# A change to a kernel

A Trainium2 kernel in raw Bass. Each change is traced through the code before it is run; then its result is given, and at the end why.

## The inputs

From the reference program:

~~~python
D_MODEL = 2048
BATCH = 1
SEQ = 256
DEPTH = 1
D_SSD = 2048
SSD_HEAD_DIM = 64
SSD_HEADS = D_SSD // SSD_HEAD_DIM
SSD_GROUPS = 4
SSD_STATE = 128
CONV_K = 5
CONV_CH = D_SSD + 2 * SSD_GROUPS * SSD_STATE
CHUNK = 128
ATT_HEADS = 16
ATT_HEAD_DIM = 64
ATT_V_DIM = 2 * ATT_HEAD_DIM
Q_COLS = 2 * ATT_HEADS * ATT_HEAD_DIM
V_COLS = ATT_HEADS * ATT_V_DIM
Q_BLOCK = 128
ROPE_THETA = 10000.0
N_BRANCHES = 2
IN_SPLITS = (D_SSD, CONV_CH, 2 * SSD_HEADS, Q_COLS, Q_COLS, V_COLS, N_BRANCHES * D_MODEL)
IN_COLS = sum(IN_SPLITS)
SPLIT_POINTS = [int(s) for s in np.cumsum(IN_SPLITS)[:-1]]
PEER_HEADS = 8
PEER_NKEYS = 128
PEER_EXPERTS = PEER_NKEYS * PEER_NKEYS
PEER_KEY_DIM = 256
PEER_HALF = PEER_KEY_DIM // 2
PEER_TOPK = 16
TOK_BLOCK = 128
PLE_DIM = 256
EPS = 1e-6
kernel_name = 'hybrid_ssd_diffattn_peer_block'
~~~

The reference program's inputs, by name, type and shape:

~~~text
x: float32 [1, 256, 2048]
p: float32 [1, 1, 256, 256]
positions: int32 [1, 256]
norm1_g: float32 [1, 2048]
w_in: float32 [1, 2048, 15424]
conv_w: float32 [1, 5, 3072]
conv_b: float32 [1, 3072]
a_log_f: float32 [1, 32]
a_log_b: float32 [1, 32]
dt_bias_f: float32 [1, 32]
dt_bias_b: float32 [1, 32]
d_skip: float32 [1, 32]
ssd_norm_g: float32 [1, 2048]
q_norm_g: float32 [1, 64]
k_norm_g: float32 [1, 64]
lam_q1: float32 [1, 64]
lam_k1: float32 [1, 64]
lam_q2: float32 [1, 64]
lam_k2: float32 [1, 64]
subln_g: float32 [1, 128]
w_ssd_br: float32 [1, 2048, 2048]
w_att_br: float32 [1, 2048, 2048]
w_out: float32 [1, 2048, 2048]
norm2_g: float32 [1, 2048]
peer_wq: float32 [1, 2048, 2048]
peer_keys: float32 [1, 8, 2, 128, 128]
peer_u: float32 [1, 16384, 2048]
peer_v: float32 [1, 16384, 2048]
norm3_g: float32 [1, 2048]
ple_gate_w: float32 [1, 2048, 2048]
ple_up_w: float32 [1, 256, 2048]
~~~

## The kernel

This version passes the check below. Parts that the changes do not touch are left out, as marked.

~~~python
from contextlib import ExitStack
import concourse.bass as bass
import numpy as np
from concourse import mybir
F32 = mybir.dt.float32
F32R = mybir.dt.float32r
I32 = mybir.dt.int32
U32 = mybir.dt.uint32
ALU = mybir.AluOpType
ACT = mybir.ActivationFunctionType
AX = mybir.AxisListType
P = 128
D = 2048
TT = 2
S = TT * P
KC = D // P
# ... lines 17 to 21 left out
EXPERT_HEADS, NKEYS, TOPK = 8, 128, 16
PICKS = EXPERT_HEADS * TOPK
# ... lines 24 to 27 left out
LOWEST = -3.0e38
SLOTS = 8
NB = 512
PIECE = 2 * NB
RING = 4
AHEAD = 2
STAGES = [("xbc", 6), ("q", 4), ("k", 4), ("v", 4), ("z", 4), ("gates", 8),
          ("ssd_out", 4), ("att_out", 4), ("w_out", 4), ("peer_q", 4), ("ple_gate", 4)]
FIRST = {}
_n = 0
for _name, _k in STAGES:
    FIRST[_name] = _n
# ... lines 40 to 42 left out
XT_0 = 57
SSD_0, SSD_STEP = 62, 10
NORM_0, NORM_STEP = 82, 4
ATT_0, ATT_STEP = 150, 4
# ... lines 47 to 52 stand in the diff
COLS = CB + XBC
R_DTB, R_ALOG, R_DSKIP, R_QG, R_KG, R_LAM, R_INV = 0, 64, 128, 160, 224, 288, 544
ROWS = 576
class Steps:
    def __init__(self, eng, sem):
        self.eng, self.sem, self.n = eng, sem, 0
    def mark(self, ins):
        ins.then_inc(self.sem, 1)
        self.n = self.n + 1
    def wait(self):
        self.eng.wait_ge(self.sem, self.n)
def turn_step(s, late):
    for k, first in TURNS.items():
        m = s - late - 8 * first
        if -8 <= m < -2:
            return k, m + 8
# ... lines 69 to 75 stand in the diff
            return ctx.enter_context(nc.sbuf_tensor(name, shape, dt))
        def sem(name):
            return ctx.enter_context(nc.semaphore(name))
        act_hi = sb("act_hi", [P, KC, S], F32R)
        act_lo = sb("act_lo", [P, KC, S], F32R)
        w_hi = sb("w_hi", [P, RING, PIECE], F32R)
        w_lo = sb("w_lo", [P, RING, PIECE], F32R)
        w_raw = sb("w_raw", [P, RING, PIECE])
        work = sb("work", [P, 14 * D])
# ... lines 85 to 92 left out
        stat = sb("stat", [P, 4, 4, TT])
        iota_i = sb("iota_i", [P, TOPK], I32)
        iota_f = sb("iota_f", [P, TOPK])
        staged = sb("staged", [P, 2 * SLOTS], I32)
        small = sb("small", [P, 2320])
# ... lines 98 to 115 left out
        v16, i16, i16f, sc16, ps16, psf, ef, esum, picks, gate, dots = carve(
            0, (KC, TOPK), (KC, TOPK), (KC, TOPK), (EXPERT_HEADS, TOPK), (EXPERT_HEADS, TOPK),
            (2, PICKS), (2, PICKS), (2, EXPERT_HEADS), (TT, PICKS), (TT, PICKS), (TT, PICKS))
        i16, ps16, picks = i16.bitcast(U32), ps16.bitcast(U32), picks.bitcast(I32)
        PS = ctx.enter_context(nc.psum_tensor("PS", [P, 8 * NB], F32))
        def blk(first, n=1):
            return work[:, first * D:(first + n) * D]
        def bank(b, n=1):
            return PS[:, b * NB:(b + n) * NB]
        def tiles(v):
            return v.rearrange("p (t d) -> p t d", t=TT)
        def by_block(v):
            return v.rearrange("p (b t n) -> p b t n", t=TT, n=NB)
        small_in = sem("small_in")
        x_in = sem("x_in")
        masks = sem("masks")
        raw_in = [sem(f"raw_in{k}") for k in range(RING)]
# ... lines 133 to 135 left out
        banks_free = sem("banks_free")
        own_act = sem("own_act")
        own_dve = sem("own_dve")
        own_pool = sem("own_pool")
# ... lines 140 to 149 stand in the diff
        pad_zero = sem("pad_zero")
        rows_in = sem("rows_in")
        conved = sem("conved")
        silued = sem("silued")
# ... lines 154 to 196 left out
        keys_in = sem("keys_in")
        h2_ready = sem("h2_ready")
        key_sum = sem("key_sum")
        key_out = sem("key_out")
        top_sub = sem("top_sub")
        top_exp = sem("top_exp")
        picked = sem("picked")
        indices_staged = sem("indices_staged")
        gathers_due = sem("gathers_due")
        row_in = [sem(f"row_in{k}") for k in range(SLOTS)]
        row_free = sem("row_free")
        gelued = sem("gelued")
        ple_in = sem("ple_in")
        ple_sum = sem("ple_sum")
        ple_out = sem("ple_out")
# ... lines 212 to 218 stand in the diff
        qkv = by_block(blk(8, 6))
        xt = tiles(blk(0, 2))
        rh = blk(2).rearrange("p (r h l) -> p r h l", r=2, h=HPG)
        em = blk(3).rearrange("p (r h l) -> p r h l", r=2, h=HPG)
        bt = tiles(blk(5)[:, 0:TT * NB])
        hs = blk(5)[:, TT * NB:TT * NB + NB]
        sq = blk(5)[:, 3 * NB:4 * NB]
        xf = blk(6)[:, 0:2 * NB].rearrange("p (r d) -> p r d", r=2)
        xd = tiles(blk(6)[:, 2 * NB:4 * NB])
        xsk = blk(7)[:, 0:NB]
        ytmp = blk(7)[:, NB:2 * NB]
        rot = blk(7)[:, 2 * NB:4 * NB].rearrange("p (k d) -> p k d", k=2)
        qkt = blk(4)[:, 0:2 * NB].rearrange("p (b s) -> p b s", b=2)
        att_t = blk(4)[:, 2 * NB:4 * NB].rearrange("p (b s) -> p b s", b=2)
        prob = blk(5).rearrange("p (b j s) -> p b j s", b=2, j=4)
        att = blk(6)[:, 0:2 * NB].rearrange("p (b t s) -> p b t s", b=2, t=TT)
        att_x = tiles(blk(6)[:, 2 * NB:3 * NB])
        z_tmp = by_block(blk(7))
        o_sq = blk(7)
# ... lines 238 to 249 stand in the diff
        g_ple = by_block(blk(6))
        JUNK = [7, 3, 0, 0]
        def head_src(n):
# ... lines 253 to 263 left out
        def read_out(s, j=1):
            if s % 8 != j or s < 8:
                return None, 0, 0
            n = s // 8 - 1
            name = [m for m, k in STAGES if FIRST[m] <= n][-1]
            return name, n - FIRST[name], n % 2
        block = ctx.enter_context(nc.Block())
        @block.sync
        def _(sp):
            for t in range(TT):
                sp.dma_start(x_sb[:, t, :], x[t]).then_inc(x_in, 16)
            for k in range(RING):
                sp.dma_start(w_raw[:, k, :], wall[k]).then_inc(raw_in[k], 16)
            with sp.Fori(1, PIECES // RING) as g:
                for k in range(RING):
                    sp.wait_ge(lo_split, RING * g - RING + k + 1)
                    sp.dma_start(w_raw[:, k, :], wall[bass.ds(RING * g + k, 1)]
                                 .rearrange("o p n -> (o p) n")).then_inc(raw_in[k], 16)
            with sp.Fori(0, D // NB) as b:
                sp.wait_ge(out_ready, b + 1)
                sp.dma_start(out[:, :, bass.ds(b * NB, NB)].rearrange("t p n -> p t n"),
                             x1[:, :, bass.ds(b * NB, NB)]).then_inc(stored, 16)
            sp.wait_ge(stored, 16 * (D // NB))
        @block.gpsimd
        def _(pool):
            own = Steps(pool, own_pool)
# ... lines 290 to 292 left out
            own.wait()
# ... lines 294 to 299 left out
            pool.iota(iota_i[:, :], pattern=[[1, TOPK]], base=0, channel_multiplier=0).then_inc(masks, 1)
            pool.wait_ge(masks, 6)
            pool.wait_ge(small_in, 64)
# ... lines 303 to 335 left out
                                   per_head(rowc[:, R_DSKIP + g * HPG:R_DSKIP + (g + 1) * HPG], SSD_DIM),
                                   ALU.mult).then_inc(skip_ready, 1)
            pool.wait_ge(o_done, ATT_HEADS)
# ... lines 339 to 348 stand in the diff
                    with pool.Fori(0, PICKS // (2 * SLOTS)) as i:
# ... lines 350 to 361 stand in the diff
                                    slot[:, s, :], None, table[:, :],
# ... lines 363 to 368 stand in the diff
            act.sem_inc(banks_free, 4)
# ... lines 370 to 379 stand in the diff
                    act.wait_ge(own_act, k + 1)
                ins = act.activation(blk(JUNK[k]), src[:, t, :], ACT.Square, accum_out=stat[:, k, 0, t:t + 1])
                ins.then_inc(squares if t else own_act, 1)
            def root(k):
                act.wait_ge(means, k + 1)
                act.activation(stat[:, k, 2, :], stat[:, k, 1, :], ACT.Sqrt).then_inc(roots, 1)
# ... lines 386 to 388 left out
            def turn(k, m):
                act.wait_ge(turned, 8 * k + m + 1)
                if k == 3:
                    act.activation(act_hi[:, 2 * m:2 * m + 2, :],
                                   bank(4 + m % 4).rearrange("p (c s) -> p c s", c=2), ACT.Copy)\
# ... lines 394 to 399 left out
            def xbc_rows(b, parity):
                act.wait_ge(pad_zero, 2)
                for m in range(2):
                    act.activation(pad[:, 4 * parity + 2 * m:4 * parity + 2 * m + 2, 2:2 + S],
                                   bank(2 * parity + m).rearrange("p (m s) -> p m s", m=2),
                                   ACT.Copy).then_inc(banks_free, 1)
            def beside_xbc(s):
                if s == 1:
                    act.wait_ge(dt_abs, 1)
                    act.activation(dtt[:, 1, :], dtt[:, 1, :], ACT.Exp, scale=-1.0).then_inc(dt_exp, 1)
                    act.activation(aexp, rowc[:, R_ALOG:R_ALOG + 64], ACT.Exp).then_inc(dt_exp, 1)
                if s == 10:
                    act.wait_ge(dec_sum, 1)
                    act.activation(ex, bank(4)[:, 0:4 * SSD_HEADS].rearrange("p (k h) -> p k h", k=4),
                                   ACT.Exp).then_inc(dec_exp, 1)
                if s == 18:
                    act.wait_ge(lam_sum, 1)
                    act.activation(lam[:, 0:2], lam[:, 0:2], ACT.Exp).then_inc(lam_exp, 1)
# ... lines 418 to 424 left out
            def beside_ssd(s):
                for m in (2 * (s - XT_0 - 1), 2 * (s - XT_0 - 1) + 1):
                    if 0 <= m < 10:
                        act.wait_ge(xt_turned, m + 1)
                        t, q = m % 2, m // 2
                        act.activation(xt[:, t, q * NB:(q + 1) * NB] if q < 4 else bt[:, t, :],
                                       bank(4 + m % 4), ACT.Copy).then_inc(xt_out, 1)
# ... lines 432 to 441 left out
                if 0 <= n < 8 and at == 6:
                    act.wait_ge(state_sum, n + 1)
                    act.activation(hs, bank(7), ACT.Copy).then_inc(state_out, 1)
# ... lines 445 to 453 left out
            def beside_att(s):
# ... lines 455 to 457 left out
                if -1 <= h < 15 and at == 0:
# ... lines 459 to 461 left out
                    act.activation(qkt[:, (h + 1) % 2, :], bank(4), ACT.Copy).then_inc(qk_out, 1)
                if 0 <= h < 16 and at == 2:
# ... lines 464 to 466 left out
                    for k in range(4):
                        ins = act.activation(prob[:, h % 2, k, :],
                                             bank(5 + k // 2)[:, (k % 2) * S:(k % 2 + 1) * S], ACT.Exp,
                                             bias=nmx[:, h % 2, k:k + 1], scale=SCALE,
                                             accum_out=rs[:, h % 2, k:k + 1])
# ... lines 472 to 487 left out
            def beside(s):
# ... lines 489 to 494 left out
                name, b, parity = read_out(s)
# ... lines 496 to 498 left out
                if name in ("q", "k", "v"):
                    for t in range(TT):
                        act.activation(qkv[:, 4 * ("q", "k", "v").index(name) + b, t, :], out_banks[t],
                                       ACT.Copy).then_inc(banks_free, 1)
                if name == "z":
# ... lines 504 to 507 left out
                    for t in range(TT):
                        act.activation(z_tmp[:, parity, t, :], out_banks[t], ACT.Silu).then_inc(banks_free, 1)
                if name == "gates":
# ... lines 511 to 514 left out
                    for t in range(TT):
                        act.activation(gates_of(b)[:, t, :], out_banks[t], ACT.Sigmoid).then_inc(banks_free, 1)
# ... lines 517 to 519 left out
                if s in (X_NORM, X_NORM + 2):
                    act.wait_ge(banks_free, 4 + 2 * FIRST["peer_q"])
                    square(2, (s - X_NORM) // 2, x1)
                if s == X_NORM + 6:
# ... lines 524 to 534 stand in the diff
                hi(n)
# ... lines 536 to 543 stand in the diff
                hi(s + AHEAD)
# ... lines 545 to 562 stand in the diff
                    for c in range(4):
                        ins = act.activation(act_hi[:, 4 * m + c, t * P:(t + 1) * P],
                                             bank(4 + m)[:, c * P:(c + 1) * P], ACT.Copy,
# ... lines 566 to 574 stand in the diff
            turn5(1)
            square(3, 0, x1)
            square(3, 1, x1)
            for s in range(8 * FIRST["ple_gate"], PIECES + 8):
                if s + AHEAD < PIECES:
                    hi(s + AHEAD)
                if s == 8 * FIRST["ple_gate"] + 3:
                    root(3)
                name, b, parity = read_out(s, 1)
# ... lines 584 to 590 stand in the diff
                        act.activation(g_ple[:, parity, t, :], bank(2 * parity + t), ACT.Sigmoid,
                                       scale=stat[:, 3, 3, t:t + 1]).then_inc(banks_free, 1)
        @block.vector
        def _(dve):
            own = Steps(dve, own_dve)
            dve.sem_inc(row_free, SLOTS)
            def step(ins):
                own.mark(ins)
                own.wait()
            def lo(n):
                dve.wait_ge(hi_split, n + 1)
                dve.tensor_tensor(w_lo[:, n % RING, :], w_raw[:, n % RING, :],
                                  w_hi[:, n % RING, :].bitcast(F32), ALU.subtract).then_inc(lo_split, 1)
            def mean(k):
                dve.wait_ge(squares, k + 1)
                dve.tensor_scalar(stat[:, k, 1, :], stat[:, k, 0, :], 1.0 / D, EPS, ALU.mult, ALU.add)\
# ... lines 607 to 613 stand in the diff
            def turn(k, m):
                dve.wait_ge(turned_hi, 8 * k + m + 1)
                if k == 3:
                    dve.tensor_tensor(act_lo[:, 2 * m:2 * m + 2, :],
                                      bank(4 + m % 4).rearrange("p (c s) -> p c s", c=2),
                                      act_hi[:, 2 * m:2 * m + 2, :].bitcast(F32), ALU.subtract)\
                        .then_inc(turned_lo, 1)
                    return
                for c in range(2):
                    ins = dve.scalar_tensor_tensor(
                        out=act_lo[:, 2 * m + c, :], in0=bank(4 + m % 4)[:, c * S:(c + 1) * S],
                        scalar=gain(k, 2 * m + c), in1=act_hi[:, 2 * m + c, :].bitcast(F32),
                        op0=ALU.mult, op1=ALU.subtract)
                ins.then_inc(turned_lo, 1)
            def dt_before():
                dve.wait_ge(dt_sum, 1)
# ... lines 630 to 654 left out
            def rotary_angles(k):
# ... lines 656 to 659 left out
                if k == 0:
# ... lines 661 to 664 left out
                    own.wait()
# ... lines 666 to 678 left out
            def lambda_sums():
# ... lines 680 to 682 left out
                dve.tensor_reduce(lam[:, 0:2], lamp, AX.X, ALU.add).then_inc(lam_sum, 1)
# ... lines 684 to 696 left out
            def conv_chunk(b, m):
                dve.wait_ge(banks_free, 4 + 2 * b + 2)
# ... lines 699 to 701 left out
                for tap in range(CONV_K):
# ... lines 703 to 706 left out
                    else:
                        own.wait()
# ... lines 709 to 740 left out
            def outputs(n):
# ... lines 742 to 747 left out
                dve.tensor_tensor(xt[:, c, g * NB:(g + 1) * NB], ytmp, xsk, ALU.add).then_inc(y_done, 1)
# ... lines 749 to 754 left out
            def head_norm(n):
                dve.wait_ge(head_sq, n + 1)
                step(dve.tensor_reduce(hstat[:, 0, 0:8], eight(sq), AX.X, ALU.add))
                dve.tensor_scalar(hstat[:, 1, 0:8], hstat[:, 0, 0:8], 1.0 / ATT_DIM, EPS,
                                  ALU.mult, ALU.add).then_inc(head_ms, 1)
            def rope(n):
# ... lines 761 to 769 left out
                own.wait()
                rc, rsn = eight(rot[:, 0, :]), eight(rot[:, 1, :])
                step(dve.tensor_tensor(eight(v)[:, :, 0:32], rc[:, :, 0:32], rsn[:, :, 32:64], ALU.subtract))
                dve.tensor_tensor(eight(v)[:, :, 32:64], rc[:, :, 32:64], rsn[:, :, 0:32],
                                  ALU.add).then_inc(roped, 1)
# ... lines 775 to 798 left out
            def maxima(h):
# ... lines 800 to 803 left out
                own.wait()
# ... lines 805 to 807 left out
            def combine(h):
# ... lines 809 to 816 left out
                own.wait()
# ... lines 818 to 824 left out
            def beside_att(s):
                h, at = att_step(s)
                if 2 <= h < 18 and at == 0:
                    dve.wait_ge(o_sum, h - 1)
                    dve.tensor_copy(qkv[:, (h - 2) // 4, :, ((h - 2) % 4) * P:((h - 2) % 4 + 1) * P],
                                    tiles(bank(7)[:, 0:S])).then_inc(o_done, 1)
# ... lines 831 to 862 left out
            def beside(s):
# ... lines 864 to 869 left out
                name, b, parity = read_out(s, 2)
                if name == "z":
                    dve.wait_ge(banks_free, 4 + 2 * (FIRST["z"] + b + 1))
                    y = xt[:, :, b * NB:(b + 1) * NB]
                    dve.tensor_tensor(y, y, z_tmp[:, parity], ALU.mult).then_inc(y_gated, 1)
                name, b, parity = read_out(s)
                out_banks = [bank(2 * parity + t) for t in range(TT)]
                if name in ("ssd_out", "att_out", "w_out"):
                    dve.wait_ge(used, RING + 8 * (s // 8))
                if name == "ssd_out":
                    for t in range(TT):
                        dve.scalar_tensor_tensor(out=mixed[:, b, t, :], in0=out_banks[t],
                                                 scalar=stat[:, 1, 3, t:t + 1], in1=mixed[:, b, t, :],
                                                 op0=ALU.mult, op1=ALU.mult).then_inc(banks_free, 1)
                if name == "att_out":
                    for t in range(TT):
                        dve.tensor_tensor(g_att[:, b, t, :], g_att[:, b, t, :], out_banks[t], ALU.mult)\
                            .then_inc(banks_free, 1)
                    dve.wait_ge(banks_free, 4 + 2 * (FIRST["att_out"] + b + 1))
                    dve.tensor_tensor(mixed[:, b], mixed[:, b], g_att[:, b], ALU.add).then_inc(mixed_ready, 1)
                if name == "w_out":
                    if b == 0:
                        dve.wait_ge(x_again, 32)
                    for t in range(TT):
                        xb = x1[:, t, b * NB:(b + 1) * NB]
                        dve.tensor_tensor(xb, xb, out_banks[t], ALU.add).then_inc(banks_free, 1)
# ... lines 896 to 900 left out
                if s == X_NORM + 8:
                    inverse(2)
                if s in (X_NORM + 10, X_NORM + 12):
                    t = (s - X_NORM - 10) // 2
                    dve.wait_ge(g2_in, 16)
                    ins = dve.scalar_tensor_tensor(out=h2[:, t, :], in0=x1[:, t, :],
                                                   scalar=stat[:, 2, 3, t:t + 1], in1=g2_sb,
# ... lines 908 to 917 stand in the diff
                ins = dve.tensor_scalar(x_sb[:, t, :], x_sb[:, t, :], stat[:, 0, 3, t:t + 1], None, ALU.mult)
            ins.then_inc(h_ready, 1)
            dve.wait_ge(small_in, 64)
            for m in range(8):
                turn(0, m)
# ... lines 923 to 980 stand in the diff
                    for c in range(4):
                        ins = dve.scalar_tensor_tensor(
                            out=act_lo[:, 4 * m + c, t * P:(t + 1) * P], in0=bank(4 + m)[:, c * P:(c + 1) * P],
                            scalar=gain(5, 4 * m + c),
                            in1=act_hi[:, 4 * m + c, t * P:(t + 1) * P].bitcast(F32),
                            op0=ALU.mult, op1=ALU.subtract)
# ... lines 987 to 1000 stand in the diff
                    for s in range(SLOTS):
                        dve.wait_ge(row_free, SLOTS + rows_used + SLOTS * i + s)
                        dve.wait_ge(row_in[s], 16 * (rows_used // SLOTS) + 16 * i + 16)
                        dve.scalar_tensor_tensor(out=x1[:, t, :], in0=slot[:, s, :],
                                                 scalar=dots[:, t, bass.ds(i * SLOTS + s, 1)],
                                                 in1=x1[:, t, :], op0=ALU.mult, op1=ALU.add)\
                            .then_inc(row_free, 1)
                rows_used += PICKS
                turn5(t)
            for s in range(8 * FIRST["ple_gate"], PIECES + 8):
                if s + AHEAD < PIECES:
                    lo(s + AHEAD)
# ... lines 1013 to 1020 stand in the diff
                    dve.wait_ge(ple_out, b + 1)
                    step(dve.tensor_tensor(g_ple[:, parity], g_ple[:, parity], up_sb[:, b], ALU.mult))
                    xs = x1[:, :, b * NB:(b + 1) * NB]
                    dve.tensor_tensor(xs, xs, g_ple[:, parity], ALU.add).then_inc(out_ready, 1)
        @block.tensor
        def _(pe):
            def mm(out_, lhs, rhs, start, stop, shared=False):
                return nc.tensor.matmul(out_, lhs, rhs, start=start, stop=stop, skip_group_check=shared)
# ... lines 1029 to 1038 left out
            def turn(k, m):
# ... lines 1040 to 1048 left out
                if k == 4:
                    pe.wait_ge(banks_free, 4 + 2 * (FIRST["w_out"] + m // 2 + 1))
                if 8 * k + m >= 4:
                    pe.wait_ge(turned_lo, 8 * k + m - 3)
# ... lines 1053 to 1057 left out
            def products(s):
                b, j = s // 8, s % 8
                name = [m for m, k in STAGES if FIRST[m] <= b][-1]
                if j == 0:
                    pe.wait_ge(banks_free, 2 * b + 2)
                for k, first in TURNS.items():
                    if b == first:
                        pe.wait_ge(turned_lo, 8 * k + j + 1)
                if name == "ple_gate" and b == FIRST[name]:
                    pe.wait_ge(turned_lo, 44 + j // 2 + 1)
                pe.wait_ge(lo_split, s + 1)
                for cc in range(2):
                    c = 2 * j + cc
                    wh = w_hi[:, s % RING, cc * NB:(cc + 1) * NB]
                    wl = w_lo[:, s % RING, cc * NB:(cc + 1) * NB]
                    if name in ("xbc", "peer_q"):
                        for m in range(4):
                            o = bank(2 * (b % 2) + m // 2)[:, (m % 2) * S:(m % 2 + 1) * S]
                            cut = slice(m * P, (m + 1) * P)
                            mm(o, wh[:, cut], act_hi[:, c, :], c == 0 and m % 2 == 0, False, True)
                            mm(o, wh[:, cut], act_lo[:, c, :], False, False, True)
                            ins = mm(o, wl[:, cut], act_hi[:, c, :], False, c == KC - 1, True)
                    else:
                        for t in range(TT):
                            o, cut = bank(2 * (b % 2) + t), slice(t * P, (t + 1) * P)
                            mm(o, act_hi[:, c, cut], wh, c == 0, False)
                            mm(o, act_hi[:, c, cut], wl, False, False)
                            ins = mm(o, act_lo[:, c, cut], wh, False, c == KC - 1)
# ... lines 1086 to 1097 stand in the diff
                    pe.wait_ge(a_ready, 1)
                    for k, (m, t, r) in enumerate(((lower, 0, 1), (upper, 1, 0), (below, 0, 0), (above, 1, 1))):
                        ins = mm(bank(4)[:, 32 * k:32 * k + 32], m[:, :], av[:, t, 32 * r:32 * r + 32],
                                 True, True)
# ... lines 1102 to 1139 left out
                if at == 9:
# ... lines 1141 to 1147 left out
                    mm(bank(7), xbc[:, 20 + g, c * P:(c + 1) * P], hs, True, True).then_inc(y_sum, 1)
# ... lines 1149 to 1181 left out
            def times_v(h):
# ... lines 1183 to 1185 left out
                for t in range(TT):
                    for kc in range(2):
                        ins = mm(bank(7)[:, t * P:(t + 1) * P],
                                 att_t[:, h % 2, kc * S + t * P:kc * S + (t + 1) * P],
                                 head_cols(2, kc, h), kc == 0, kc == 1)
                ins.then_inc(o_sum, 1)
            def beside_att(s):
# ... lines 1193 to 1199 left out
                if 1 <= h < 17 and at == 1:
                    turn_att(h - 1)
                if 1 <= h < 17 and at == 3:
# ... lines 1203 to 1208 stand in the diff
            dt_products()
            for s in range(8 * FIRST["ple_gate"]):
                products(s)
                if s < ATT_0 - 3:
                    beside_ssd(s)
                else:
                    beside_att(s)
# ... lines 1216 to 1230 stand in the diff
                for t in range(TT):
                    for c in range(2):
                        ins = mm(bank(2 * (b % 2) + t), pt_sb[:, c, t * P:(t + 1) * P],
                                 up_sb[:, b, c, :], c == 0, c == 1)
                ins.then_inc(ple_sum, 1)
            for t in range(TT):
                pe.wait_ge(row_free, SLOTS + 2 * (t + 1) * PICKS)
                for m in range(4):
                    if t:
                        pe.wait_ge(turned_lo, 40 + m + 1)
# ... lines 1241 to 1244 left out
            pe.wait_ge(ple_out, 4)
            for s in range(8 * FIRST["ple_gate"], PIECES):
# ... lines 1247 to 1249 left out
def kernel(**inputs):
# ... lines 1251 to 1255 left out
    at = np.cumsum([0, D, XBC * P, 2 * SSD_HEADS, D, D, D, 2 * D])
# ... lines 1257 to 1260 left out
    wall = np.concatenate([_columns(parts[name], n) for name, n in STAGES])
    def chunks(g):
        return g.reshape(-1, P).T
    cols = np.concatenate([
# ... lines 1265 to 1270 left out
    rows = np.concatenate([
# ... lines 1272 to 1296 left out
~~~

## The check

Each version is built for the chip and then run in the instruction-level simulator with its race detector on. The run must end, and the outputs must be finite and agree with the reference within bounds. A version can fail by a data race, a semaphore race, a deadlock, NaN or inf, wrong values, a read of memory that it has not written, or a refusal by the build. The simulator fills memory that was never written with NaN and refuses most reads of bytes that still belong to an earlier tile.

## Change 1, to the kernel above

~~~diff
--- before.py
+++ after.py
@@ -47,6 +47,7 @@
 O_NORM = 219
 Y_NORM = 179
 X_NORM = 339
+KEYS_0 = 350
 TURNS = {1: FIRST["ssd_out"], 2: FIRST["att_out"], 3: FIRST["w_out"], 4: FIRST["peer_q"]}
 G1, GS, G2, G3, GA, CW = 0, 16, 32, 48, 64, 65
 CB = CW + XBC * CONV_K
@@ -69,7 +70,7 @@
         if 2 <= m < 4:
             return k, m + 4
     return None
-def build(nc, x, wall, wdt, cols, rows, pos, g2, keys_t, peer_u, peer_v, p_t, ple_up, out):
+def build(nc, x, wall, wdt_in, cols, rows, pos, g2, keys_t, peer_u, peer_v, p_t, ple_up, out):
     ctx = ExitStack()
     with ctx:
         def sb(name, shape, dt=F32):
@@ -140,10 +141,13 @@
         squares = sem("squares")
         means = sem("means")
         roots = sem("roots")
+        inverses = sem("inverses")
         h_ready = sem("h_ready")
         turned = sem("turned")
         turned_hi = sem("turned_hi")
         turned_lo = sem("turned_lo")
+        dt_hi = sem("dt_hi")
+        dt_lo = sem("dt_lo")
         dt_sum = sem("dt_sum")
         dt_abs = sem("dt_abs")
         dt_exp = sem("dt_exp")
@@ -212,7 +216,7 @@
         out_ready = sem("out_ready")
         stored = sem("stored")
         x_sb = tiles(blk(0, 2))
-        wdt_sb = blk(10)[:, 0:KC * 64].rearrange("p (c n) -> p c n", c=KC)
+        wdt = blk(10)[:, 0:PIECE]
         xbc = blk(2, 3).rearrange("p (c s) -> p c s", c=XBC)
         conv = blk(11).rearrange("p (m s) -> p m s", m=8)
         pad = blk(12, 2)[:, 0:8 * (S + 4)].rearrange("p (m s) -> p m s", m=8)
@@ -238,12 +242,13 @@
         mixed, g_att = by_block(blk(2, 2)), by_block(blk(10, 2))
         x1 = tiles(blk(12, 2))
         h2 = tiles(blk(8, 2))
-        g2_sb = blk(4)
-        keys_sb = blk(5).rearrange("p (n k) -> p n k", n=KC)
-        pq = blk(6, 2).rearrange("p (n s) -> p n s", n=KC)
-        key_scores = [blk(10 + t).rearrange("p (n k) -> p n k", n=KC) for t in range(TT)]
-        cand = blk(0).rearrange("p (h c) -> p h c", h=EXPERT_HEADS)
-        onehot = blk(1).rearrange("p (k c) -> p k c", c=TOPK)
+        g2_sb = blk(5)
+        keys_sb = blk(6).rearrange("p (n k) -> p n k", n=KC)
+        pq = blk(7).rearrange("p (b n s) -> p b n s", b=2, n=4)
+        scores_0 = blk(10)[:, 0:2 * NB].rearrange("p (b n k) -> p b n k", b=2, n=4)
+        cand = blk(10)[:, 2 * NB:2 * NB + TOPK * TOPK]
+        onehot = blk(10)[:, 3 * NB:4 * NB].rearrange("p (k c) -> p k c", c=TOPK)
+        scores_1 = blk(11).rearrange("p (b n k) -> p b n k", b=4, n=4)
         slot = blk(0, SLOTS).rearrange("p (n d) -> p n d", n=SLOTS)
         pt_sb, = carve(0, (2, S))
         up_sb = by_block(blk(10, 2))
@@ -339,10 +344,8 @@
             for t in range(TT):
                 pool.dma_start(x1[:, t, :], x[t]).then_inc(x_again, 16)
             pool.dma_start(g2_sb, g2[0:1, :].to_broadcast([P, D])).then_inc(g2_in, 16)
-            pool.dma_start(blk(5), keys_t).then_inc(keys_in, 16)
-            pool.wait_ge(picked, TT)
-            pool.dma_start(blk(10, 2), ple_up).then_inc(ple_in, 16)
-            pool.dma_start(small[:, 0:2 * S], p_t).then_inc(ple_in, 16)
+            pool.dma_start(blk(6), keys_t).then_inc(keys_in, 16)
+            pool.wait_ge(h2_ready, 1)
             done = 0
             for t in range(TT):
                 for table in (peer_u, peer_v):
@@ -350,12 +353,16 @@
                         for half in range(2):
                             first = done + half * SLOTS + 2 * SLOTS * i
                             pool.wait_ge(row_free, first + 1)
+                            if table is peer_u and half == 0:
+                                pool.wait_ge(picked, EXPERT_HEADS * t + i + 1)
                             pool.tensor_copy(staged[:, half * SLOTS:(half + 1) * SLOTS],
                                              picks[:, t, bass.ds(i * 2 * SLOTS + half * SLOTS, SLOTS)])\
                                 .then_inc(indices_staged, 1)
                             pool.wait_ge(indices_staged, done // SLOTS + 2 * i + half + 1)
                             for s in range(SLOTS):
                                 pool.wait_ge(row_free, first + s + 1)
+                                if done == 0 and half == 0 and s == 6:
+                                    pool.wait_ge(key_sum, 4)
                                 pool.sem_inc(gathers_due, 1)
                                 k = half * SLOTS + s
                                 pool.indirect_dma_start(
@@ -363,6 +370,10 @@
                                     bass.IndirectOffsetOnAxis(ap=staged[:, k:k + 1], axis=0),
                                 ).then_inc(row_in[s], 16)
                     done += PICKS
+                    if done == PICKS:
+                        pool.wait_ge(picked, TT * EXPERT_HEADS)
+                        pool.dma_start(blk(10, 2), ple_up).then_inc(ple_in, 16)
+                        pool.dma_start(small[:, 0:2 * S], p_t).then_inc(ple_in, 16)
         @block.scalar
         def _(act):
             act.sem_inc(used, RING)
@@ -370,10 +381,12 @@
             act.dma_start(colc[:, :], cols).then_inc(small_in, 16)
             act.dma_start(rowc[:, :], rows[0:1, :].to_broadcast([P, ROWS])).then_inc(small_in, 16)
             act.dma_start(pos_i[:, :], pos).then_inc(small_in, 16)
-            act.dma_start(blk(10)[:, 0:KC * 64], wdt).then_inc(small_in, 16)
+            act.dma_start(wdt, wdt_in).then_inc(small_in, 16)
             def hi(n):
                 act.wait_ge(raw_in[n % RING], 16 * (n // RING + 1))
                 act.wait_ge(used, n + 1)
+                if n == RING - 1:
+                    act.wait_ge(dt_sum, 1)
                 act.activation(w_hi[:, n % RING, :], w_raw[:, n % RING, :], ACT.Copy).then_inc(hi_split, 1)
             def square(k, t, src):
                 if t:
@@ -524,11 +537,25 @@
                     root(2)
                 if name == "peer_q":
                     pq_rows(b, parity)
+                name, b, parity = read_out(s, 5)
+                if name == "peer_q":
+                    key_rows(b)
+            def key_rows(b):
+                act.wait_ge(key_sum, b + 1)
+                if b == 0:
+                    act.wait_ge(inverses, 3)
+                if b >= 2:
+                    act.wait_ge(picked, 2 * b - 2)
+                for t, dst in ((0, scores_0[:, b % 2]), (1, scores_1[:, b])):
+                    act.activation(dst, bank(4 + 2 * (b % 2) + t).rearrange("p (n k) -> p n k", n=4),
+                                   ACT.Copy, scale=stat[:, 2, 3, t:t + 1]).then_inc(key_out, 1)
             def pq_rows(b, parity):
                 if b == 0:
                     act.wait_ge(head_ms, 18)
+                if b >= 2:
+                    act.wait_ge(key_sum, b - 1)
                 for m in range(2):
-                    act.activation(pq[:, 4 * b + 2 * m:4 * b + 2 * m + 2, :],
+                    act.activation(pq[:, b % 2, 2 * m:2 * m + 2, :],
                                    bank(2 * parity + m).rearrange("p (m s) -> p m s", m=2), ACT.Copy)\
                         .then_inc(banks_free, 1)
             for n in range(AHEAD):
@@ -536,8 +563,9 @@
             for t in range(TT):
                 act.wait_ge(x_in, 32)
                 square(0, t, x_sb)
+            act.wait_ge(small_in, 64)
+            act.activation(w_hi[:, RING - 1, :], wdt, ACT.Copy).then_inc(dt_hi, 1)
             root(0)
-            act.wait_ge(small_in, 64)
             for m in range(8):
                 turn(0, m)
             for s in range(8 * FIRST["ple_gate"]):
@@ -545,18 +573,7 @@
                 beside(s)
             act.wait_ge(used, RING + 8 * FIRST["ple_gate"])
             pq_rows(3, 1)
-            for t in range(TT):
-                act.wait_ge(key_sum, t + 1)
-                if t == 0:
-                    act.wait_ge(h2_ready, 1)
-                act.activation(key_scores[t], bank(4 * t, 4).rearrange("p (n k) -> p n k", n=KC), ACT.Copy,
-                               scale=stat[:, 2, 3, t:t + 1]).then_inc(key_out, 1)
-            for t in range(TT):
-                act.wait_ge(top_sub, t + 1)
-                act.activation(gate[:, t, :], gate[:, t, :], ACT.Exp).then_inc(top_exp, 1)
-            for b in range(D // NB):
-                act.wait_ge(ple_sum, b + 1)
-                act.activation(up_sb[:, b], tiles(bank(2 * (b % 2), 2)), ACT.Copy).then_inc(ple_out, 1)
+            key_rows(3)
             def turn5(t):
                 for m in range(4):
                     act.wait_ge(turned, 40 + 4 * t + m + 1)
@@ -566,9 +583,14 @@
                                              scale=gain(5, 4 * m + c))
                     ins.then_inc(turned_hi, 1)
             for t in range(TT):
+                act.wait_ge(top_sub, (t + 1) * EXPERT_HEADS)
+                act.activation(gate[:, t, :], gate[:, t, :], ACT.Exp).then_inc(top_exp, 1)
                 act.wait_ge(row_free, SLOTS + (2 * t + 1) * PICKS)
                 act.activation(dots[:, t, :], dots[:, t, :], ACT.Gelu).then_inc(gelued, 1)
                 if t == 0:
+                    for b in range(D // NB):
+                        act.wait_ge(ple_sum, b + 1)
+                        act.activation(up_sb[:, b], tiles(bank(2 * (b % 2), 2)), ACT.Copy).then_inc(ple_out, 1)
                     act.wait_ge(row_free, SLOTS + 2 * PICKS)
                     turn5(0)
             act.wait_ge(row_free, SLOTS + 4 * PICKS)
@@ -584,7 +606,7 @@
                 if name == "ple_gate":
                     act.wait_ge(used, RING + 8 * (s // 8))
                     if b == 0:
-                        act.wait_ge(means, 5)
+                        act.wait_ge(inverses, 4)
                     if b >= 2:
                         act.wait_ge(out_ready, b - 1)
                     for t in range(TT):
@@ -607,7 +629,8 @@
                     .then_inc(means, 1)
             def inverse(k):
                 dve.wait_ge(roots, k + 1)
-                step(dve.reciprocal(stat[:, k, 3, :], stat[:, k, 2, :]))
+                dve.reciprocal(stat[:, k, 3, :], stat[:, k, 2, :]).then_inc(inverses, 1)
+                dve.wait_ge(inverses, k + 1)
             def gain(k, c):
                 at = GA if k == 2 else {0: G1, 1: GS, 4: G2, 5: G3}[k] + c
                 return colc[:, at:at + 1]
@@ -908,10 +931,82 @@
                                                    op0=ALU.mult, op1=ALU.mult)
                     if t:
                         ins.then_inc(h2_ready, 1)
+                b, at = (s - KEYS_0) // 8, (s - KEYS_0) % 8
+                if b == 0 and at == 0:
+                    step(dve.tensor_copy(iota_f[:, :], iota_i[:, :]))
+                if 0 <= b < 3:
+                    key_steps(b, at)
+            def top16(rows):
+                for r in range(2):
+                    eight_at = slice(8 * r, 8 * r + 8)
+                    for src, vals, idx in rows:
+                        own.mark(dve.max(vals[:, eight_at], src))
+                    own.wait()
+                    for src, vals, idx in rows:
+                        own.mark(dve.max_index(idx[:, eight_at], vals[:, eight_at], src))
+                    own.wait()
+                    if r == 0:
+                        for src, vals, idx in rows:
+                            own.mark(dve.match_replace(src, vals[:, 0:8], src, LOWEST))
+                        own.wait()
+            def best_keys(t, h):
+                dve.wait_ge(key_out, 2 * (h // 2) + t + 1)
+                src = (scores_0[:, (h // 2) % 2], scores_1[:, h // 2])[t]
+                top16([(src[:, 2 * (h % 2) + k, :], v16[:, 2 * h + k, :], i16[:, 2 * h + k, :])
+                       for k in range(2)])
+            def best_sums(t, h):
+                a0, a1 = v16[:, 2 * h, :], v16[:, 2 * h + 1, :]
+                step(dve.tensor_tensor(cand.rearrange("p (a b) -> p a b", a=TOPK),
+                                       a0.unsqueeze(2).to_broadcast([P, TOPK, TOPK]),
+                                       a1.unsqueeze(1).to_broadcast([P, TOPK, TOPK]), ALU.add))
+                top16([(cand, sc16[:, h, :], ps16[:, h, :])])
+                dve.tensor_scalar(gate[:, t, h * TOPK:(h + 1) * TOPK], sc16[:, h, :], sc16[:, h, 0:1], None,
+                                  ALU.subtract).then_inc(top_sub, 1)
+            def experts(t, h):
+                n = 2 * TOPK
+                at = slice(h * TOPK, h * TOPK + n)
+                pk = picks[:, t, at]
+                pos16 = ps16.rearrange("p h k -> p (h k)")[:, at].bitcast(I32)
+                step(dve.tensor_copy(i16f[:, 2 * h:2 * h + 4, :], i16[:, 2 * h:2 * h + 4, :]))
+                for k in range(2):
+                    if k == 0:
+                        step(dve.tensor_scalar(pk, pos16, 4, None, ALU.logical_shift_right))
+                    else:
+                        step(dve.tensor_scalar(pk, pos16, TOPK - 1, None, ALU.bitwise_and))
+                    step(dve.tensor_copy(psf[:, k, at], pk))
+                    step(dve.tensor_tensor(onehot, psf[:, k, at].unsqueeze(2).to_broadcast([P, n, TOPK]),
+                                           iota_f[:, :].unsqueeze(1).to_broadcast([P, n, TOPK]), ALU.is_equal))
+                    oh = onehot.rearrange("p (h k) c -> p h k c", h=2)
+                    ii = i16f.rearrange("p (h k) c -> p h k c", k=2)[:, h:h + 2, k, :]
+                    step(dve.tensor_tensor(oh, oh, ii.unsqueeze(2).to_broadcast([P, 2, TOPK, TOPK]), ALU.mult))
+                    step(dve.tensor_reduce(ef[:, k, at], onehot, AX.X, ALU.add))
+                step(dve.scalar_tensor_tensor(out=psf[:, 0, at], in0=ef[:, 0, at], scalar=float(NKEYS),
+                                              in1=ef[:, 1, at], op0=ALU.mult, op1=ALU.add))
+                dve.tensor_copy(pk, psf[:, 0, at]).then_inc(picked, 2)
+            def softmax(t):
+                dve.wait_ge(top_exp, t + 1)
+                g3 = gate[:, t, :].rearrange("p (h k) -> p h k", h=EXPERT_HEADS)
+                step(dve.tensor_reduce(esum[:, 0, :], g3, AX.X, ALU.add))
+                step(dve.reciprocal(esum[:, 1, :], esum[:, 0, :]))
+                step(dve.tensor_tensor(g3, g3, esum[:, 1, :].unsqueeze(2).to_broadcast([P, EXPERT_HEADS, TOPK]),
+                                       ALU.mult))
+            def key_steps(b, at):
+                if at in (1, 3):
+                    best_keys(0, 2 * b + at // 2)
+                if at in (2, 4):
+                    best_sums(0, 2 * b + at // 2 - 1)
+                if at == 5:
+                    experts(0, 2 * b)
+            def key_rest():
+                for s in range(8 * FIRST["ple_gate"], KEYS_0 + 32):
+                    key_steps((s - KEYS_0) // 8, (s - KEYS_0) % 8)
             for b in range(2):
                 dve.memset(pad[:, 4 * b:4 * b + 4, :], 0.0).then_inc(pad_zero, 1)
             for n in range(AHEAD):
                 lo(n)
+            dve.wait_ge(dt_hi, 1)
+            dve.tensor_tensor(w_lo[:, RING - 1, :], wdt, w_hi[:, RING - 1, :].bitcast(F32), ALU.subtract)\
+                .then_inc(dt_lo, 1)
             mean(0)
             inverse(0)
             for t in range(TT):
@@ -923,58 +1018,7 @@
             for s in range(8 * FIRST["ple_gate"]):
                 lo(s + AHEAD)
                 beside(s)
-            step(dve.tensor_copy(iota_f[:, :], iota_i[:, :]))
-            def top16(n, src, vals, idx):
-                for r in range(2):
-                    for k in range(n):
-                        own.mark(dve.max(vals[:, k, 8 * r:8 * r + 8], src[:, k, :]))
-                    own.wait()
-                    for k in range(n):
-                        own.mark(dve.max_index(idx[:, k, 8 * r:8 * r + 8], vals[:, k, 8 * r:8 * r + 8],
-                                               src[:, k, :]))
-                    own.wait()
-                    if r == 0:
-                        for k in range(n):
-                            own.mark(dve.match_replace(src[:, k, :], vals[:, k, 0:8], src[:, k, :], LOWEST))
-                        own.wait()
-            for t in range(TT):
-                dve.wait_ge(key_out, t + 1)
-                top16(KC, key_scores[t], v16, i16)
-                step(dve.tensor_copy(i16f, i16))
-                vv = v16.rearrange("p (h k) c -> p h k c", k=2)
-                c4 = cand.rearrange("p h (a b) -> p h a b", a=TOPK)
-                step(dve.tensor_tensor(c4, vv[:, :, 0, :].unsqueeze(3).to_broadcast([P, EXPERT_HEADS, TOPK, TOPK]),
-                                       vv[:, :, 1, :].unsqueeze(2).to_broadcast([P, EXPERT_HEADS, TOPK, TOPK]),
-                                       ALU.add))
-                top16(EXPERT_HEADS, cand, sc16, ps16)
-                g3 = gate[:, t, :].rearrange("p (h k) -> p h k", h=EXPERT_HEADS)
-                dve.tensor_tensor(g3, sc16, sc16[:, :, 0:1].to_broadcast([P, EXPERT_HEADS, TOPK]),
-                                  ALU.subtract).then_inc(top_sub, 1)
-                pos16 = ps16.rearrange("p h k -> p (h k)").bitcast(I32)
-                pk = picks[:, t, :]
-                for k in range(2):
-                    if k == 0:
-                        step(dve.tensor_scalar(pk, pos16, 4, None, ALU.logical_shift_right))
-                    else:
-                        step(dve.tensor_scalar(pk, pos16, TOPK - 1, None, ALU.bitwise_and))
-                    step(dve.tensor_copy(psf[:, k, :], pk))
-                    step(dve.tensor_tensor(onehot, psf[:, k, :].unsqueeze(2).to_broadcast([P, PICKS, TOPK]),
-                                           iota_f[:, :].unsqueeze(1).to_broadcast([P, PICKS, TOPK]),
-                                           ALU.is_equal))
-                    oh = onehot.rearrange("p (h k) c -> p h k c", h=EXPERT_HEADS)
-                    ii = i16f.rearrange("p (h k) c -> p h k c", k=2)[:, :, k, :]
-                    step(dve.tensor_tensor(oh, oh, ii.unsqueeze(2).to_broadcast([P, EXPERT_HEADS, TOPK, TOPK]),
-                                           ALU.mult))
-                    step(dve.tensor_reduce(ef[:, k, :], onehot, AX.X, ALU.add))
-                step(dve.scalar_tensor_tensor(out=psf[:, 0, :], in0=ef[:, 0, :], scalar=float(NKEYS),
-                                              in1=ef[:, 1, :], op0=ALU.mult, op1=ALU.add))
-                dve.tensor_copy(pk, psf[:, 0, :]).then_inc(picked, 1)
-                dve.wait_ge(picked, t + 1)
-                dve.wait_ge(top_exp, t + 1)
-                step(dve.tensor_reduce(esum[:, 0, :], g3, AX.X, ALU.add))
-                step(dve.reciprocal(esum[:, 1, :], esum[:, 0, :]))
-                step(dve.tensor_tensor(g3, g3, esum[:, 1, :].unsqueeze(2).to_broadcast([P, EXPERT_HEADS, TOPK]),
-                                       ALU.mult))
+            key_rest()
             def turn5(t):
                 for m in range(4):
                     dve.wait_ge(turned_hi, 40 + 4 * t + m + 1)
@@ -987,14 +1031,27 @@
                     ins.then_inc(turned_lo, 1)
             rows_used = 0
             for t in range(TT):
-                with dve.Fori(0, PICKS // SLOTS) as i:
-                    for s in range(SLOTS):
-                        dve.wait_ge(row_in[s], 16 * (rows_used // SLOTS) + 16 * i + 16)
-                        dve.scalar_tensor_tensor(out=slot[:, s, :], in0=slot[:, s, :], scalar=1.0,
-                                                 in1=h2[:, t, :], op0=ALU.mult, op1=ALU.mult,
-                                                 accum_out=dots[:, t, bass.ds(i * SLOTS + s, 1)])\
-                            .then_inc(row_free, 1)
+                def dot(i, s, at):
+                    dve.wait_ge(row_in[s], 16 * (rows_used // SLOTS) + 16 * i + 16)
+                    dve.scalar_tensor_tensor(out=slot[:, s, :], in0=slot[:, s, :], scalar=1.0,
+                                             in1=h2[:, t, :], op0=ALU.mult, op1=ALU.mult,
+                                             accum_out=dots[:, t, at]).then_inc(row_free, 1)
+                if t == 0:
+                    for i in range(PICKS // SLOTS):
+                        for s in range(SLOTS):
+                            dot(i, s, slice(i * SLOTS + s, i * SLOTS + s + 1))
+                            if s == 1 and i % 2 == 0:
+                                best_keys(1, i // 2)
+                            if s == 1 and i % 2 == 1:
+                                best_sums(1, i // 2)
+                            if s == 5 and i % 4 == 3:
+                                experts(1, i // 2 - 1)
+                else:
+                    with dve.Fori(0, PICKS // SLOTS) as i:
+                        for s in range(SLOTS):
+                            dot(i, s, bass.ds(i * SLOTS + s, 1))
                 rows_used += PICKS
+                softmax(t)
                 dve.wait_ge(gelued, t + 1)
                 step(dve.tensor_tensor(dots[:, t, :], dots[:, t, :], gate[:, t, :], ALU.mult))
                 with dve.Fori(0, PICKS // SLOTS) as i:
@@ -1013,8 +1070,7 @@
                 if s == 8 * FIRST["ple_gate"] + 2:
                     mean(3)
                 if s == 8 * FIRST["ple_gate"] + 5:
-                    dve.wait_ge(roots, 4)
-                    dve.reciprocal(stat[:, 3, 3, :], stat[:, 3, 2, :]).then_inc(means, 1)
+                    inverse(3)
                 name, b, parity = read_out(s, 2)
                 if name == "ple_gate":
                     dve.wait_ge(banks_free, 4 + 2 * (s // 8))
@@ -1086,12 +1142,14 @@
                 ins.then_inc(used, 1)
             def dt_products():
                 pe.wait_ge(turned_lo, 8)
-                pe.wait_ge(small_in, 64)
+                pe.wait_ge(dt_lo, 1)
                 for t in range(TT):
                     for c in range(KC):
-                        for part, a in enumerate((act_hi, act_lo)):
-                            ins = mm(bank(4)[:, t * 64:(t + 1) * 64], a[:, c, t * P:(t + 1) * P].bitcast(F32),
-                                     wdt_sb[:, c, :], c == 0 and part == 0, c == KC - 1 and part == 1)
+                        o = bank(4)[:, t * 64:(t + 1) * 64]
+                        cut, w = slice(t * P, (t + 1) * P), slice(c * 64, (c + 1) * 64)
+                        mm(o, act_hi[:, c, cut], w_hi[:, RING - 1, w], c == 0, False)
+                        mm(o, act_hi[:, c, cut], w_lo[:, RING - 1, w], False, False)
+                        ins = mm(o, act_lo[:, c, cut], w_hi[:, RING - 1, w], False, c == KC - 1)
                 ins.then_inc(dt_sum, 1)
             def beside_ssd(s):
                 if s == 8:
@@ -1203,6 +1261,18 @@
                     times_v(h - 1)
                 if 0 <= h < 14 and at == 3:
                     turn_qk(h + 2)
+            def key_products(b):
+                pe.wait_ge(keys_in, 16)
+                pe.wait_ge(banks_free, 4 + 2 * (FIRST["peer_q"] + b + 1))
+                if b == 0:
+                    pe.wait_ge(turned_lo, 40)
+                if b >= 2:
+                    pe.wait_ge(key_out, 2 * b - 2)
+                for t in range(TT):
+                    for n in range(4):
+                        ins = mm(bank(4 + 2 * (b % 2) + t)[:, n * NKEYS:(n + 1) * NKEYS],
+                                 pq[:, b % 2, n, t * P:(t + 1) * P], keys_sb[:, 4 * b + n, :], True, True)
+                ins.then_inc(key_sum, 1)
             pe.wait_ge(masks, 6)
             for m in range(8):
                 turn(0, m)
@@ -1216,15 +1286,12 @@
                 due = turn_step(s, 0)
                 if due:
                     turn(*due)
-            pe.wait_ge(keys_in, 16)
-            pe.wait_ge(banks_free, 4 + 2 * FIRST["ple_gate"])
-            for t in range(TT):
-                for n in range(KC):
-                    ins = mm(bank(4 * t + n // 4)[:, (n % 4) * NKEYS:(n % 4 + 1) * NKEYS],
-                             pq[:, n, t * P:(t + 1) * P], keys_sb[:, n, :], True, True)
-                ins.then_inc(key_sum, 1)
+                name, b, parity = read_out(s, 3)
+                if name == "peer_q":
+                    key_products(b)
+            key_products(3)
             pe.wait_ge(ple_in, 32)
-            pe.wait_ge(key_out, 2)
+            pe.wait_ge(key_out, 8)
             for b in range(D // NB):
                 if b >= 2:
                     pe.wait_ge(ple_out, b - 1)
~~~

### Trace

1. The diff, in order.
 - `KEYS_0 = 350`; parameter `wdt` becomes `wdt_in`; new semaphores `inverses`, `dt_hi`, `dt_lo`.
 - `wdt` is a [P, 1024] view of blk(10).
 - `g2_sb` moves to blk(5), `keys_sb` to blk(6), `pq` to blk(7) as two halves. `scores_0`, `cand`, `onehot` lie in blk(10); `scores_1` in blk(11).
 - Pool: keys DMA to blk(6), waits on `h2_ready`, `picked`, `key_sum`; `ple_up` and `p_t` loads move after the first gather pass.
 - ACT: `dt_hi` copy into w_hi slot 3, `hi(3)` gated on `dt_sum`, new `key_rows`, moved Exp and `up_sb` copies.
 - DVE: `inverse` on its own semaphore, routing per head, `key_steps`, unrolled first dot pass, `softmax` moved.
 - PE: dt products through hi/lo weights; `key_products(b)` in banks 4 to 7.

2. Numbers. FIRST gives w_out 38, peer_q 42, ple_gate 46; PIECES is 400 and the main loop ends at s=367. `read_out(s, j)` names peer_q blocks 0, 1, 2 at s=345, 353, 361 (j=1), 347, 355, 363 (j=3) and 349, 357, 365 (j=5). Block 3 is called after the loop on ACT and PE. `key_steps` has b=0 at 350..357, b=1 at 358..365, and b=2 starting at 366. `key_rest` resumes at 368 with at=2 and ends at 381, so all at values 1..5 of blocks 0..3 occur once.

3. dt path. Is slot 3 of w_hi/w_lo shared with piece 3? ACT writes `w_hi[:, RING - 1, :]` after `small_in` 64 (four DMAs of 16), inc `dt_hi`. DVE waits `dt_hi` 1, writes w_lo, inc `dt_lo`. PE waits `turned_lo` 8 and `dt_lo` 1, then `dt_sum`. `hi(3)` is issued at ACT s=1 and waits `dt_sum` 1; `lo(3)` waits `hi_split` 4, which follows. PE reaches `dt_products` before products(0), so neither wait is circular. KC*64 = 1024 = PIECE, and every operand is F32R. Both t groups share bank 4 but run one after the other, so t=1's start clears only bits, not t=0's finished data, as the Trainium skill's PSUM page states. This closes.

4. `inverse(k)`: reciprocal incs `inverses`, DVE waits k+1. k=0, 2, 3 are visible; the k=1 call lies in lines left out. ACT reads `stat[:, 2, 3]` after `inverses` 3, set at DVE s=347, and `stat[:, 3, 3]` after 4. Both reads are covered if k=1 is called once, as the use of `stat[:, 1, 3]` requires.

5. PSUM for keys. b=0 uses banks 4, 5, b=1 banks 6, 7. `turned_lo` 40 covers turn 4's readers. b=2 waits `key_out` 2 and b=3 waits 4, exactly both t copies of b-2. pq is filled under `banks_free`, waited as 4+2*(42+b+1) = 90 for b=0. `pq[:, b % 2]` is rewritten for b=2 after `key_sum` 1 and for b=3 after 2. No matmul still reads that half.

6. Scores. `scores_0[:, b % 2]` is rewritten for b=2 after `picked` 2 and for b=3 after 4. `experts(0, 0)` incs by 2 at s=355 and `experts(0, 2)` at s=363, after all reads of those blocks. `scores_1` has four distinct blocks. `best_keys` waits 2*(h//2)+t+1: h=0,t=0 gives 1; h=7,t=1 gives 8, matching the t order in `key_rows`.

7. Deadlock across the three engines? DVE at s=351 waits `key_out` 1, from ACT s=349. ACT there first needs hi(351), so `used` 352, so products(347); its lo(347) was issued at DVE s=345. PE's key products at 347 need ACT's s=345 rows. ACT s=365 waits `picked` 2, set by DVE s=355. DVE s=367 waits `key_out` 5 from ACT s=365 and hi(369), which needs products(365). ACT's `key_rows(3)` needs `picked` 4 (DVE s=363) and `key_sum` 4. Each edge points back in s, so no cycle.

8. Slots over live buffers. Slot n is blk(n). Pool waits `h2_ready` 1, after the last read of g2 (blk 5) and after square(2)'s junk in blk(0). mixed in blk(2,2) was consumed before w_out could give x1. Are keys (blk 6) and pq (blk 7) overwritten? `if done == 0 and half == 0 and s == 6: pool.wait_ge(key_sum, 4)` precedes slots 6 and 7, and Pool issues in order; `key_sum` 4 ends the last key product. That closes both.
 Keys loading into blk(6) after `o_done` 16: att was turned, copied and multiplied before `o_sum`, hence before `o_done`. pq in blk(7) follows `head_ms` 18, which covers o_sq's normalisation; z_tmp is much older. g2 in blk(5) replaces prob, whose combine precedes `o_done`. The hidden uses of att_x cannot be read directly.

9. Gathers. Trip i copies picks of head i (16 rows). i=0 waits `picked` 1, met at 2; i=1 waits 2; i=2 waits 3, met at 4; i=7 waits 8. For t=1 the waits 9..16 are met by the second half. peer_v reads picks already awaited.

10. DVE first pass. i even runs `best_keys(1, i // 2)`, i odd `best_sums`; `experts` at i=3, 7, 11, 15 gives h=0, 2, 4, 6, each after sums h and h+1. `key_rest` has finished t=0, so v16, i16, sc16, ps16 may be reused. Same-engine dependent reads all have `own.wait` between. The final `picked` write and `top_sub` write feed other engines through their semaphores. The dots call needs no routing result from t=1, so Pool and DVE do not block each other.

11. `ple_up` and `p_t` loads: Pool waits `picked` 16 = 4*2+4*2. `p_t` covers the first 512 columns, v16 and i16 (256 each); both are last read before the last `experts` inc. gate and dots lie beyond column 512. blk(10,2) is likewise finished. PE waits `ple_in` 32 and `key_out` 8; banks 0..3 were freed by the `banks_free` 96 wait in `key_products(3)`.

12. ACT tail. `top_sub` 8, Exp, `row_free` 136, Gelu, then PLE copies, then turn5(0). DVE softmax waits `top_exp` 1 and then `gelued` 1; neither needs PLE. PE does PLE before its `row_free` wait. `top_sub` 16 is reached during the t=0 pass. No cycle.

13. Shapes and legality. onehot is 32*16 = 512; cand 256; a 32-pick slice pairs with `i16f[:, h:h+2, k]`. `ps16` sliced and bitcast stays 4-byte integer for the shift and mask. iota_f is filled at s=350, before `experts` at 355; iota_i's writer is reached through `masks` 6, PE turns and `turned_hi`. Small is carved to 2320 exactly.

14. Nothing failed. The riskiest new access is the early gather into slots 6 and 7 over keys and pq, closed by `pool.wait_ge(key_sum, 4)`. The remaining doubt is in the lines left out, mainly hidden uses of blk(5) to blk(7) and of small. The forecast is a pass.

Verdict before the run: it passes the check (chance of passing: 83 in 100).

### Result

The version passed the check.

## Why change 1 passed

A near version deadlocked:

~~~text
DeadlockException: Deadlock detected!
simulate(): machine quiescent with 44 timeline(s) still parked — deadlock:
  core 0 I-12462: parked on SemWait { wait: SyncWait { sync_type: semaphore, id: 108, ant_name: Some("lo_split"), wait_mode: sem_ge_imm, wait_value: Some(353), wait_reg: None }, receive_overhead_ns: 29 }
  core 0 I-124
~~~

From that version to this one (the hunks that bear on the fault; 4 others are left out):

~~~diff
--- before.py
+++ after.py
@@ -142,4 +142,5 @@
         means = sem("means")
         roots = sem("roots")
+        inverses = sem("inverses")
         h_ready = sem("h_ready")
         turned = sem("turned")
@@ -543,5 +544,5 @@
                 act.wait_ge(key_sum, b + 1)
                 if b == 0:
-                    act.wait_ge(h2_ready, 1)
+                    act.wait_ge(inverses, 3)
                 if b >= 2:
                     act.wait_ge(picked, 2 * b - 2)
@@ -629,5 +630,6 @@
             def inverse(k):
                 dve.wait_ge(roots, k + 1)
-                step(dve.reciprocal(stat[:, k, 3, :], stat[:, k, 2, :]))
+                dve.reciprocal(stat[:, k, 3, :], stat[:, k, 2, :]).then_inc(inverses, 1)
+                dve.wait_ge(inverses, k + 1)
             def gain(k, c):
                 at = GA if k == 2 else {0: G1, 1: GS, 4: G2, 5: G3}[k] + c
~~~

The easiest place to break is ACT's `key_rows(0)`, called at s=349. The scale column it reads must be ready without ACT waiting on a later trip of the vector engine. `act.wait_ge(inverses, 3)` does that: `inverse(2)` runs at `X_NORM + 8` = 347, and DVE gets through that trip without anything from ACT's s=350.

The near version waited there on `h2_ready`, which is raised at `X_NORM + 12` = 351. To reach 351, DVE must pass `lo(352)` at s=350. That waits for `hi(352)`, which ACT issues at s=350, after s=349. So ACT waits for DVE's 351 and DVE waits for ACT's 350.

The message fits: `lo_split` never reached 353, the count that `lo(352)` would give. The parked instruction is likely PE's `products(352)`: the message shows an immediate value and no register, while the sync engine's refill wait of the same value is computed from the loop variable `g`. The message does not name the engine.

The `inverses` semaphore and its increment in `inverse` let ACT wait for just the reciprocal. The rule is in the code: each engine runs its stream in order, so a wait must not need a later trip that itself needs what this engine issues after that wait.

On a chip. No chip run of this version is shown, and a pass in the simulator leaves that open.

The trace in hindsight. Steps 4 and 7 decided it: step 4 placed `inverses` 3 at DVE s=347, and step 7 followed ACT, DVE and PE round the key block.

Step 7 is false in "Each edge points back in s": DVE's `lo(369)` at s=367 needs `hi(369)`, which ACT issues at s=367, the same trip. An edge of the same kind, `lo(352)` on `hi(352)` at s=350, closed the near version's cycle. Step 14 ranked the gather over keys first; the ACT wait was the tighter place.

Steps 4 and 8 rested partly on left-out lines, the `inverse(1)` call and the uses of blk(5) to blk(7). The pass settles both for the simulator.

To carry over. When work of one engine is threaded into a pipelined loop, check each new wait against the trip in which its increment is issued, counting hand-offs made within the same trip. Wait for the smallest result actually read, not for a later one.
